# A change to a kernel

A Trainium2 kernel in raw Bass. Each change is traced through the code before it is run; then its result is given, and at the end why.

## The inputs

From the reference program:

~~~python
D_MODEL = 1024
BATCH = 1
SEQ = 512
DEPTH = 2
DEC_BATCH = 8
DEC_SEQ = 4
PAST_LEN = 4096
PAGE_SIZE = 128
N_A_LAYERS = DEPTH // 2
N_B_LAYERS = DEPTH - N_A_LAYERS
GLA_HEADS = 4
GLA_DK = (D_MODEL // 2) // GLA_HEADS
GLA_DV = D_MODEL // GLA_HEADS
GLA_GATE_RANK = 16
GLA_GATE_TEMP = 16.0
GLA_CHUNK = 64
MLA_HEADS = 8
MLA_NOPE = 128
MLA_ROPE = 64
MLA_V = 128
MLA_Q_RANK = 384
MLA_KV_RANK = 256
ROPE_THETA = 10000.0
Q_BLOCK = 128
FFN_DIM = 2816
CONV_W = 3
EPS = 1e-6
kernel_name = 'yoco_gla_mla_convffn_step'
~~~

The reference program's inputs, by name, type and shape:

~~~text
x_prompt: float32 [1, 512, 1024]
x_sample: float32 [8, 4, 1024]
state_gla: float32 [1, 8, 4, 128, 256]
state_ffn_conv: float32 [2, 8, 2, 2816]
cache_ckv: float32 [320, 128, 256]
cache_krope: float32 [320, 128, 64]
page_table: int32 [8, 32]
norm_mix_pre: float32 [2, 1024]
norm_mix_post: float32 [2, 1024]
norm_ffn_pre: float32 [2, 1024]
norm_ffn_post: float32 [2, 1024]
ffn_w_gate: float32 [2, 1024, 2816]
ffn_w_up: float32 [2, 1024, 2816]
ffn_conv_w: float32 [2, 3, 2816]
ffn_conv_b: float32 [2, 2816]
ffn_w_down: float32 [2, 2816, 1024]
gla_w_q: float32 [1, 1024, 512]
gla_w_k: float32 [1, 1024, 512]
gla_w_v: float32 [1, 1024, 1024]
gla_w_gk1: float32 [1, 1024, 16]
gla_w_gk2: float32 [1, 16, 512]
gla_b_gk: float32 [1, 512]
gla_w_r: float32 [1, 1024, 1024]
gla_norm: float32 [1, 256]
gla_w_o: float32 [1, 1024, 1024]
mla_kv_src_norm: float32 [1024]
mla_w_dkv: float32 [1024, 256]
mla_kv_norm: float32 [256]
mla_w_kr: float32 [1024, 64]
mla_w_uk: float32 [256, 8, 128]
mla_w_uv: float32 [256, 8, 128]
mla_w_dq: float32 [1, 1024, 384]
mla_q_norm: float32 [1, 384]
mla_w_uq: float32 [1, 384, 1536]
mla_w_o: float32 [1, 1024, 1024]
~~~

## The kernel

This version passes the check below. Parts that the changes do not touch are left out, as marked.

~~~python
import numpy as np
import concourse.bass as bass
from concourse import mybir
from contextlib import ExitStack
F32 = mybir.dt.float32
F32R = mybir.dt.float32r
U32 = mybir.dt.uint32
I32 = mybir.dt.int32
ALU = mybir.AluOpType
ACT = mybir.ActivationFunctionType
AX = mybir.AxisListType
P = 128
D = 1024
DC = D // P
SEQ, NSEQ, TS = 512, 8, 4
NS = NSEQ * TS
NT = SEQ + NS
# ... lines 18 to 24 left out
H_M, NOPE, ROPE, VD = 8, 128, 64, 128
QR, KVR = 384, 256
QC, KC = QR // P, KVR // P
# ... lines 28 to 33 left out
SCALE = (NOPE + ROPE) ** -0.5
# ... lines 35 to 45 left out
P_G1, P_G2, P_F0A, P_F0B, P_M1, P_UQ, P_UK, P_UV, P_M3, P_F1A, P_F1B, P_END = np.cumsum(
# ... lines 47 to 51 left out
class Steps:
    def __init__(self, eng, sem):
        self.eng, self.sem, self.n, self.i, self.per = eng, sem, 0, None, 0
    def up(self):
        self.n += 1
        return 1
    def now(self):
        return self.n if self.i is None else self.i * self.per + self.n
    def wait(self):
        self.eng.wait_ge(self.sem, self.now())
# ... lines 62 to 67 left out
def trunk_program(nc, io):
    ctx = ExitStack()
    with ctx:
        def sem(name):
            return ctx.enter_context(nc.semaphore(name))
        base = (nc.sbuf_base + 31) // 32 * 32
        top = [0]
        def at(name, off, shape, dt=F32):
            n = 4 * int(np.prod(shape[1:]))
            top[0] = max(top[0], off + n)
            return nc.alloc_sbuf_tensor_at(name, shape, dt, offset=base + off)
# ... lines 79 to 85 left out
        hi_off = pos[0]
# ... lines 87 to 89 left out
        ident = keep("ident", [P, P])
# ... lines 91 to 100 left out
        Z = A0 + 34816
# ... lines 102 to 114 left out
        S = at("S", G, [P, H_G, 2, DV])
# ... lines 116 to 145 left out
        ckf = at("ckf", Z + 34816, [P, KC, NT])
        ck_h = at("ck_h", Z + 39168, [P, KC, SEQ], F32R)
        ck_l = at("ck_l", Z + 43264, [P, KC, SEQ], F32R)
        krf = at("krf", Z + 47360, [P, NT])
        wukt = at("wukt", Z + 49536, [P, H_M, KVR])
        wuvr = at("wuvr", Z + 57728, [P, KC, H_M * VD])
        newmask = at("newmask", Z + 65920, [P, NSEQ, NS])
# ... lines 153 to 160 left out
        cq_l = at("cq_l", Z + 86016, [P, QC, NT], F32R)
        rot = at("rot", Z + 92544, [P, 2, NT])
        rstd_q = at("rstd_q", Z + 96896, [P, 2, HALF])
        pr = at("pr", Z + 68608, [P, 2, SEQ])
        kn = at("kn", Z + 72960, [P, H_M, SEQ])
        vm = at("vm", Z + 89344, [P, 4, H_M * VD])
        pst = at("pst", Z + 105728, [P, 4, 32])
        qabs = at("qabs", Z + 39168, [P, KC, NSEQ, 32])
# ... lines 169 to 184 stand in the diff
        px = ctx.enter_context(nc.psum_tensor("px", [P, 4, 512], F32))
        banks = [lin[:, k, :] for k in range(4)] + [px[:, k, :] for k in range(4)]
        def col(name, k=0, n=1):
            return par[:, PCOL[name] + k:PCOL[name] + k + n]
        raw_ready = [sem("raw_ready0"), sem("raw_ready1")]
        w_hi, w_lo = sem("w_hi"), sem("w_lo")
        w_used = sem("w_used")
        evac = sem("evac")
        mid = sem("mid")
        x_in = [sem(f"x_in{k}") for k in range(4)]
        cst = sem("cst")
        gla_in = sem("gla_in")
        xh_done, xl_done = sem("xh_done"), sem("xl_done")
        sq_done, sq_used = sem("sq_done"), sem("sq_used")
        stat_ps, stat_ln, rstd_done = sem("stat_ps"), sem("stat_ln"), sem("rstd_done")
        t_done, x_done = sem("t_done"), sem("x_done")
        y_out = sem("y_out")
# ... lines 202 to 205 left out
        z_ps, z_free, sp_a, sp_done, b_done, e_done, dl_done, d_done, qkd = (sem(n) for n in (
            "z_ps", "z_free", "sp_a", "sp_done", "b_done", "e_done", "dl_done", "d_done", "qkd"))
        vt_ps, vt_free, silu_done = sem("vt_ps"), sem("vt_free"), sem("silu_done")
        a_ps, kdt_ps, am_done, kdt_done, ds_ps, int0_ps, o_ps, s_upd = (sem(n) for n in (
            "a_ps", "kdt_ps", "am_done", "kdt_done", "ds_ps", "int0_ps", "o_ps", "s_upd"))
        osq, oln, ors, on_done, ot_ps, og_done, oh_done, ol_done = (sem(n) for n in (
            "osq", "oln", "ors", "on_done", "ot_ps", "og_done", "oh_done", "ol_done"))
        qem_done, kdm_done, dss_ps, ss_upd, gla_out, mz = (sem(n) for n in (
            "qem_done", "kdm_done", "dss_ps", "ss_upd", "gla_out", "mz"))
        st_in, st_out = [sem("st_in0"), sem("st_in1")], [sem("st_out0"), sem("st_out1")]
        cs_in, us_done, c_done, gelu_done, g2_done, ah_done, al_done, cb_out, v_step, p_step = (sem(n) for n in (
            "cs_in", "us_done", "c_done", "gelu_done", "g2_done", "ah_done", "al_done", "cb_out", "v_step", "p_step"))
        mla_in, wk_in, ck_norm, ckh_done, ckl_done, cqh_done, cql_done, rot_ps, rot_done, kv_out = (sem(n) for n in (
            "mla_in", "wk_in", "ck_norm", "ckh_done", "ckl_done", "cqh_done", "cql_done", "rot_ps", "rot_done", "kv_out"))
        qa_ps, qa_done, qr_done, ckn_ps, ckn_done = (sem(n) for n in ("qa_ps", "qa_done", "qr_done", "ckn_ps", "ckn_done"))
        sc_ps, mx_done, pe_done, pn_done, pt_ps, pt_done, pv_ps, mh_done, ml_done = (sem(n) for n in (
# ... lines 222 to 230 stand in the diff
        def unit(n):
            i, h = divmod(n, H_G)
            return (i, h, slice(i * P, (i + 1) * P), P) if i < TILES else (i, h, slice(SEQ, NT), NS)
        tile_signal = {}
        for t in range(T_M1):
            tile_signal[t] = (w_used, t + 1 if t < T_F0B else P_F0B + 2 * (t - T_F0B) + 2)
        for t in range(T_M1, T_UQ):
            tile_signal[t] = (w_used, P_M1 + t - T_M1 + 1)
        n_mid = 0
        for t0, t1, p0, per in ((T_UQ, T_UK, P_UQ, 3), (T_UK, T_M3, P_UK, 4)):
            for t in range(t0, t1):
                if (t - t0) % per == per - 1:
                    tile_signal[t] = (w_used, p0 + (t - t0) // per + 1)
                else:
                    n_mid += 1
                    tile_signal[t] = (mid, n_mid)
        for t in range(T_M3, T_END):
            tile_signal[t] = (w_used, P_M3 + t - T_M3 + 1 if t < T_F1B else P_F1B + 2 * (t - T_F1B) + 2)
        def latent(g, j, lo=0, hi=KVR):
            first = j * ROW + (ROPE if j % 2 else 0)
# ... lines 251 to 256 stand in the diff
        @block.sync
        def _(sp_):
            def load_panel(p, src):
                slot = p % 2
                if p >= 2:
                    sp_.wait_ge(w_lo, p - 1)
                sp_.dma_start(w_raw[:, slot, 0:src.shape[-1]], src).then_inc(raw_ready[slot], 16)
            def load_run(src, p0, s0, count):
# ... lines 265 to 276 left out
            sp_.dma_start(ident[:], io["consts"][:, 0:128]).then_inc(cst, 16)
# ... lines 278 to 302 left out
            def ffn_loads(layer, pa, sa, pb):
                load_panel(pa, io["w8"][sa])
                load_panel(pa + 1, io["w8"][sa + 1])
                sp_.wait_ge(w_used, pa)
# ... lines 307 to 316 left out
            sp_.wait_ge(w_used, P_M1)
            for dst, src in ((swap[:], io["consts"][:, 256:384]), (causal[:], io["consts"][:, 552:680]),
                             (newmask[:].rearrange("p a b -> p (a b)"), io["consts"][:, 680:936]),
# ... lines 320 to 328 left out
            load_run(io["w9"], P_UQ, 0, 4)
            sp_.wait_ge(ck_norm, KC)
            sp_.dma_start(io["ckv"], ckf[:]).then_inc(kv_out, 16)
            sp_.wait_ge(rot_done, 3)
            sp_.dma_start(io["krope"], krf[0:ROPE, :]).then_inc(kv_out, 16)
            load_run(io["w8"], P_UK, s8 + 6, 4)
            load_panel(P_M3, io["w8"][s8 + 10])
            load_panel(P_M3 + 1, io["w8"][s8 + 11])
# ... lines 337 to 346 stand in the diff
                    page = sp_.value_load(page_ids[0:1, 4 * g + j:4 * g + j + 1], min_val=0, max_val=io["n_pool"] - 1)
                    cols = slice(0, ROW) if j % 2 else slice(ROPE, ROPE + ROW)
                    sp_.dma_start(pages[k][:, j * ROW:(j + 1) * ROW], io["cache"][page, :, cols]).then_inc(pg_ready[k], 16)
            load_run(io["w8"], P_M3 + 2, s8 + 12, 6)
            ffn_loads(1, P_F1A, s8 + 18, P_F1B)
            sp_.wait_ge(us_done, 2 * FC * 4)
            sp_.dma_start(io["conv_out"][1], cb[:]).then_inc(cb_out, 16)
# ... lines 354 to 360 left out
        def _(pool):
# ... lines 362 to 372 left out
            def residual(event):
                for ch in range(DC):
                    pool.wait_ge(t_done, DC * event + ch + 1)
                    g.tensor_tensor(x[:, ch, :], x[:, ch, :], tb[:, ch % 2, :], ALU.add).then_inc(x_done, 1)
            def ffn(layer, pa, ta):
# ... lines 378 to 381 left out
                def chunk(i, f):
# ... lines 383 to 398 left out
                    g.tensor_tensor(gl[:], gl[:], flat(rstd_x[:]), ALU.mult).then_inc(g2_done, 1)
# ... lines 400 to 430 left out
        def _(act):
            fn = nc.scalar.activation
            def split_hi(p, cols=None):
# ... lines 434 to 436 left out
                if p >= 2:
                    act.wait_ge(w_used, p - 1)
                n = P * chunks_of(p)
                fn(w_h[:, p % 2, 0:n], w_raw[:, p % 2, 0:n], ACT.Copy).then_inc(w_hi, 1)
            def split_hi_at(i, step, p, chunks):
                act.wait_ge(raw_ready[p % 2], i * (8 * step) + 16 * (p // 2 + 1))
                act.wait_ge(w_used, i * step + (p - 1))
                n = P * chunks
                fn(w_h[:, p % 2, 0:n], w_raw[:, p % 2, 0:n], ACT.Copy).then_inc(w_hi, 1)
            def split_x(out, ch, gain, n):
                fn(out[:, ch, :], x[:, ch, :], ACT.Copy, scale=gain).then_inc(xh_done, 1)
            def square(i, src):
                if i >= 2:
                    act.wait_ge(sq_used, i - 1)
                fn(sq[:, i % 2, :], src, ACT.Square).then_inc(sq_done, 1)
            def log_exp_table():
                nc.scalar.preload_act_table_set("natural_log_exp_and_others")
            def rstd(n, width, out):
                act.wait_ge(stat_ps, n + 1)
                fn(out[:], px[:, 0:2, 0:HALF], ACT.Ln, scale=1.0 / width, bias=col("eps")).then_inc(stat_ln, 1)
                act.wait_ge(stat_ln, n + 1)
                fn(out[:], out[:], ACT.Exp, scale=-0.5).then_inc(rstd_done, 1)
# ... lines 459 to 518 left out
            act.wait_ge(w_used, P_G2)
# ... lines 520 to 543 left out
            def ffn(layer, pa, ta, pb, tb_, n_stat):
                f0 = layer * FC
                split_hi_next = lambda k: split_hi(pa + k)
                def chunk(i, f, steady):
# ... lines 548 to 557 left out
                    fn(gl[:], c[:], ACT.Gelu_apprx_tanh).then_inc(gelu_done, 1)
# ... lines 559 to 564 left out
                    fn(out, a_f[:], ACT.Copy).then_inc(ah_done, 1)
# ... lines 566 to 571 left out
                with act.Fori(0, DC // 2 - 1) as i:
                    for m in range(2):
# ... lines 574 to 577 left out
                        fn(sq[:, (i0 + m) % 2, :], y_ffn[:, i * 2 + m, :], ACT.Square).then_inc(sq_done, 1)
# ... lines 579 to 598 left out
            for r in range(KC):
                act.wait_ge(ck_norm, r + 1)
                fn(ck_h[:, r, :], ckf[:, r, 0:SEQ], ACT.Copy).then_inc(ckh_done, 1)
            split_hi(P_M1 + 6)
            for k in range(QC):
                act.wait_ge(evac, T_M1 + 4 + k)
                square(SQ_BASE[6] + k, cq[:, k, :])
                fn(cq_h[:, k, :], cq[:, k, :], ACT.Copy, scale=col("q_norm", k)).then_inc(cqh_done, 1)
# ... lines 607 to 611 left out
            act.wait_ge(w_used, P_M3)
            fn(ckn[:], px[0:NS, 1, 0:KVR], ACT.Copy).then_inc(ckn_done, 1)
            NM = H_M * TILES
# ... lines 615 to 617 left out
            def probs(n):
                h, qb = divmod(n, TILES)
# ... lines 620 to 623 left out
                fn(pr[:, n % 2, 0:keys], banks[n % 3][:, 0:keys], ACT.Exp, scale=SCALE, bias=pst[:, 1, n:n + 1],
                   accum_out=pst[:, 2, n:n + 1]).then_inc(pe_done, 1)
            def probs_turned(n):
                h, qb = divmod(n, TILES)
# ... lines 628 to 630 left out
                fn(pt[:, 0:qb + 1, qb * P:(qb + 1) * P],
                   tr_bank[n % 2][:, 0:(qb + 1) * P].rearrange("p (k t) -> p k t", t=P), ACT.Copy).then_inc(pt_done, 1)
            def head_hi(h):
                act.wait_ge(pv_ps, h + 1)
                fn(xg_h[:, h, 0:SEQ], pv_bank[h % 2][:], ACT.Copy).then_inc(mh_done, 1)
            probs(0)
            for n in range(NM):
                if n + 1 < NM:
                    probs(n + 1)
                if n % TILES == 1 and n > TILES:
# ... lines 641 to 673 stand in the diff
            fn(xg_h[:, :, SEQ:NT], banks[5][:, 0:H_M * NS].rearrange("p (h t) -> p h t", h=H_M), ACT.Copy).then_inc(fin_h, 1)
            split_hi(P_M3)
            split_hi(P_M3 + 1)
            output_squares(P_M3, T_M3, 1, SQ_BASE[7], y_mix)
            rstd(7, D, rstd_y)
            next_input(2, xg_h, ("ffn_pre", DC), SQ_BASE[8], None)
            ffn(1, P_F1A, T_F1A, P_F1B, T_F1B, 8)
        @block.vector
        def _(dve):
            v = nc.vector
            step = Steps(dve, v_step)
# ... lines 685 to 689 left out
            def leave(t, out, scale=None):
                complete(t)
                if scale is None:
                    v.tensor_copy(halves(out), lin2(t)).then_inc(evac, 1)
                else:
                    v.tensor_tensor(halves(out), lin2(t), scale[:], ALU.mult).then_inc(evac, 1)
            def add_square(i, first, n):
# ... lines 697 to 701 left out
                else:
                    dve.wait_ge(sq_used, i)
                    v.tensor_tensor(flat(ssq[:]), flat(ssq[:]), sq[:, i % 2, :], ALU.add).then_inc(sq_used, 1)
            def split_x_lo(h_, l_, ch, gain, n):
                dve.wait_ge(xh_done, n)
                v.scalar_tensor_tensor(out=l_[:, ch, :], in0=x[:, ch, :], scalar=gain, in1=h_[:, ch, :].bitcast(F32),
                                       op0=ALU.mult, op1=ALU.subtract).then_inc(xl_done, 1)
# ... lines 709 to 716 left out
            def gate(h):
# ... lines 718 to 720 left out
                v.tensor_scalar(halves(zb[:]), px[:, 2:4, 0:HALF], col("b_gk", h), None, ALU.add).then_inc(z_free, 1)
                dve.wait_ge(z_free, h + 1)
                dve.wait_ge(sp_done, h + 1)
                v.scalar_tensor_tensor(out=lg[:], in0=zb[:], scalar=0.0, in1=sp[:], op0=ALU.min, op1=ALU.subtract).then_inc(v_step, step.up())
                step.wait()
                if h:
                    dve.wait_ge(e_done, 2 * h)
                v.tensor_tensor_scan(out=bc[:], data0=reset[:], data1=lg[:], initial=0.0, op0=ALU.mult, op1=ALU.add).then_inc(b_done, 1)
# ... lines 729 to 733 left out
            def decay(h):
# ... lines 735 to 737 left out
                v.scalar_tensor_tensor(out=g_q[:, h, :], in0=g_q[:, h, :], scalar=DK ** -0.5, in1=eb[:], op0=ALU.mult, op1=ALU.mult).then_inc(qkd, 1)
                v.tensor_tensor(g_kd[:, h, :], g_k[:, h, :], dd[:], ALU.mult).then_inc(qkd, 1)
                v.tensor_tensor(g_k[:, h, :], g_k[:, h, :], ebi[:], ALU.mult).then_inc(qkd, 1)
# ... lines 741 to 743 left out
            for t in range(P_G2):
                if t == 0:
                    dve.wait_ge(rstd_done, 1)
                    complete(0)
                    v.tensor_tensor(halves(g_gk[:]), lin2(0, RANK), rstd_x[0:RANK], ALU.mult).then_inc(evac, 1)
# ... lines 749 to 778 left out
            def spread_keys(n):
# ... lines 780 to 783 left out
                v.tensor_tensor(kdm[:], banks[1][0:NS, 0:P].unsqueeze(1).to_broadcast([NS, NSEQ, P]),
                                bmask[:].unsqueeze(2).to_broadcast([NS, NSEQ, P]), ALU.mult).then_inc(kdm_done, 1)
            def state_updates(n):
                i, h, tok, w = unit(n)
                if i < TILES:
# ... lines 789 to 791 left out
                    else:
                        dve.wait_ge(s_upd, 2 * (n - H_G) + 2)
                        dve.wait_ge(o_ps, n - H_G + 1)
                        v.scalar_tensor_tensor(out=S[:, h, 1, :], in0=S[:, h, 0, :], scalar=el[:, h, 2 * i:2 * i + 1],
                                               in1=banks[2][:, 0:DV], op0=ALU.mult, op1=ALU.add).then_inc(s_upd, 1)
# ... lines 797 to 864 left out
            def ffn(layer, pa, ta, pb, tb_, n_stat):
# ... lines 866 to 877 left out
                def chunk(i, f):
                    at_f = lambda base_, per: base_ + per * f if i is None else i * per + (base_ + per)
                    chunk_ = f if i is None else i + 1
                    dve.wait_ge(w_used, at_f(pa + 1, 2))
                    if i is not None or f or layer:
                        dve.wait_ge(us_done, at_f(4 * f0, 4))
                    v.tensor_tensor(halves(u[:, 2:2 + NT]), lin2(ta), rstd_x[:], ALU.mult).then_inc(evac, 1)
# ... lines 885 to 888 left out
                    dve.wait_ge(w_used, at_f(pa + 2, 2))
                    dve.wait_ge(g2_done, at_f(f0 + 1, 1))
                    v.tensor_tensor(halves(a_f[:]), halves(gl[:]), lin2(ta + 1), ALU.mult).then_inc(evac, 1)
                    dve.wait_ge(ah_done, at_f(f0 + 1, 1))
                    v.tensor_tensor(a_l[:, chunk_, :], a_f[:], a_h[:, chunk_, :].bitcast(F32), ALU.subtract).then_inc(al_done, 1)
                step.wait()
# ... lines 895 to 900 left out
                def tile(i, m):
                    dve.wait_ge(w_used, pb + 2 * m + 2 if i is None else i * 4 + (pb + 2 * m + 2))
# ... lines 903 to 909 left out
                    else:
                        dve.wait_ge(sq_used, i0 + m if i is None else i * 2 + (i0 + m))
                        v.tensor_tensor(flat(ssq[:]), flat(ssq[:]), sq[:, (i0 + m) % 2, :], ALU.add).then_inc(sq_used, 1)
# ... lines 913 to 920 left out
            def rotate(n, dst):
                dve.wait_ge(rot_ps, n + 1)
                v.tensor_tensor(halves(rot[:, 0, :]), px[:, 2:4, 0:HALF], halves(sin[:]), ALU.mult).then_inc(rot_done, 1)
                v.tensor_tensor(rot[:, 1, :], dst, cos[:], ALU.mult).then_inc(rot_done, 1)
                dve.wait_ge(rot_done, 3 * n + 2)
                v.tensor_tensor(dst, rot[:, 0, :], rot[:, 1, :], ALU.add).then_inc(rot_done, 1)
# ... lines 927 to 937 left out
            for r in range(KC):
                v.scalar_tensor_tensor(out=ckf[:, r, :], in0=ckf[:, r, :], scalar=col("kv_norm", r), in1=flat(rstd_y[:]),
                                       op0=ALU.mult, op1=ALU.mult).then_inc(ck_norm, 1)
            for r in range(KC):
                dve.wait_ge(ckh_done, r + 1)
                dve.wait_ge(ck_norm, r + 1)
                v.tensor_tensor(ck_l[:, r, :], ckf[:, r, 0:SEQ], ck_h[:, r, :].bitcast(F32), ALU.subtract).then_inc(ckl_done, 1)
            dve.wait_ge(mla_in, 16 * 7)
            rotate(0, krf[:])
            for k in range(QC):
# ... lines 948 to 951 left out
                v.scalar_tensor_tensor(out=cq_l[:, k, :], in0=cq[:, k, :], scalar=col("q_norm", k), in1=cq_h[:, k, :].bitcast(F32),
                                       op0=ALU.mult, op1=ALU.subtract).then_inc(cql_done, 1)
# ... lines 954 to 967 left out
            dve.wait_ge(w_used, P_M3)
            dve.wait_ge(qa_ps, 1)
            dve.wait_ge(rot_done, 15)
            for r in range(KC):
                v.tensor_copy(qabs[:, r].rearrange("p b (h t) -> p h b t", t=TS),
                              px[:, 0, r * H_M * NS:(r + 1) * H_M * NS].rearrange("p (h b t) -> p h b t", h=H_M, t=TS)).then_inc(qa_done, 1)
            for to in range(2):
                for odd in range(2):
                    v.tensor_copy(qrs[ROPE * to:ROPE * to + ROPE].rearrange("p b (j e t) -> p j e b t", j=4, t=TS)[:, :, odd],
                                  q[ROPE * odd:ROPE * odd + ROPE, 8:12, SEQ:NT].rearrange("p j (b t) -> p j b t", t=TS)).then_inc(qr_done, 1)
            NM = H_M * TILES
            pv_bank = (banks[5], banks[6])
            def maxima(n):
                h, qb = divmod(n, TILES)
                keys = causal_keys(qb)
                s_ = banks[n % 3]
                dve.wait_ge(sc_ps, n + 1)
                v.tensor_tensor(s_[:, keys - P:keys], s_[:, keys - P:keys], causal[:], ALU.add).then_inc(v_step, step.up())
                step.wait()
                v.reduce_max(pst[:, 0, n:n + 1], s_[:, 0:keys], AX.X).then_inc(v_step, step.up())
                step.wait()
                v.tensor_scalar(pst[:, 1, n:n + 1], pst[:, 0, n:n + 1], -SCALE, None, ALU.mult).then_inc(mx_done, 1)
            def norm_probs(n):
                keys = causal_keys(n % TILES)
                dve.wait_ge(pe_done, n + 1)
                v.reciprocal(pst[:, 3, n:n + 1], pst[:, 2, n:n + 1]).then_inc(v_step, step.up())
                step.wait()
                v.tensor_scalar(pr[:, n % 2, 0:keys], pr[:, n % 2, 0:keys], pst[:, 3, n:n + 1], None, ALU.mult).then_inc(pn_done, 1)
            def head_lo(h):
                dve.wait_ge(mh_done, h + 1)
                v.tensor_tensor(xg_l[:, h, 0:SEQ], pv_bank[h % 2][:], xg_h[:, h, 0:SEQ].bitcast(F32), ALU.subtract).then_inc(ml_done, 1)
            maxima(0)
            for n in range(NM):
                if n + 1 < NM:
                    maxima(n + 1)
                norm_probs(n)
# ... lines 1004 to 1052 stand in the diff
            dve.wait_ge(fin_ps, NSEQ + 3)
            v.reciprocal(fl[:, 1, :], banks[0][:, 0:NSEQ]).then_inc(fin_v, 1)
# ... lines 1055 to 1061 stand in the diff
                v.tensor_copy(olat[:, r].rearrange("p h (b t) -> p b h t", t=TS),
                              banks[4][:, r * NSEQ * NS:(r + 1) * NSEQ * NS].rearrange("p (b h t) -> p b h t", b=NSEQ, t=TS)).then_inc(fin_v, 1)
            dve.wait_ge(fin_ps, NSEQ + 5)
            dve.wait_ge(fin_h, 1)
            v.tensor_tensor(xg_l[:, :, SEQ:NT], banks[5][:, 0:H_M * NS].rearrange("p (h t) -> p h t", h=H_M),
                            xg_h[:, :, SEQ:NT].bitcast(F32), ALU.subtract).then_inc(fin_l, 1)
            output_tiles(T_M3, SQ_BASE[7], 7, y_mix)
            next_input(2, 7, T_F1A, y_mix, ("mix_post", DC), 4, ("ffn_pre", DC), SQ_BASE[8])
# ... lines 1070 to 1073 left out
        def _(pe):
            mm = nc.tensor.matmul
# ... lines 1076 to 1080 left out
            def tile_matmuls(slot, out_set, x_h, x_l, chunks, w0=0, start=True, stop=True, arrive=None):
                n = len(chunks)
                for k, ch in enumerate(chunks):
                    if arrive is not None:
                        pe.wait_ge(xl_done, arrive + k + 1)
                    for m, (w, v) in enumerate(((w_h, x_h), (w_h, x_l), (w_l, x_h))):
                        for half in range(2):
                            last = mm(lin[:, 2 * out_set + half, 0:HALF], w[:, slot, (w0 + k) * P:(w0 + k + 1) * P],
# ... lines 1089 to 1091 left out
            def panel(p, t, x_h, x_l, arrive=None):
                take_panel(p)
                free_set(t)
                tile_matmuls(p % 2, t % 2, x_h, x_l, range(DC), arrive=arrive).then_inc(w_used, 1)
            def stat(n):
# ... lines 1097 to 1100 left out
                mm(px[:, 1, 0:HALF], ones[:], ssq[:, 1, :], start=True, stop=True).then_inc(stat_ps, 1)
            pe.wait_ge(cst, 48)
            for p in range(P_G2):
# ... lines 1104 to 1116 left out
                if 10 <= p <= 17:
# ... lines 1118 to 1123 left out
                    nc.tensor.transpose(px[0:NS, 1, 0:P], vr[:, (9 + n) % 2, SEQ:NT], ident[:]).then_inc(vt_ps, 1)
# ... lines 1125 to 1130 left out
            def intra(n):
# ... lines 1132 to 1135 left out
                mm(banks[0][0:w, 0:w], g_k[:, h, tok], g_q[:, h, tok], start=True, stop=True).then_inc(a_ps, 1)
# ... lines 1137 to 1140 left out
                nc.tensor.transpose(banks[1][0:w, 0:P], g_kd[:, h, tok], ident[:]).then_inc(kdt_ps, 1)
# ... lines 1142 to 1206 left out
            def ffn(layer, pa, ta, pb, tb_, event, n_stat):
# ... lines 1208 to 1211 left out
                with pe.Fori(0, FC - 1) as i:
                    for k in range(2):
                        pe.wait_ge(w_lo, i * 2 + (pa + k + 3))
                        pe.wait_ge(evac, i * 2 + (ta + k + 1))
                        tile_matmuls((pa + k) % 2, (ta + k) % 2, xg_h, xg_l, range(DC)).then_inc(w_used, 1)
                pe.wait_ge(al_done, f0 + FC)
                with pe.Fori(0, DC // 2) as i:
                    for m in range(2):
                        for k in range(2):
# ... lines 1221 to 1223 left out
                            tile_matmuls((pb + k) % 2, (tb_ + m) % 2, a_h, a_l, range(11 * k, 11 * k + 11),
                                         start=k == 0, stop=k == 1).then_inc(w_used, 1)
# ... lines 1226 to 1246 left out
            for k in range(4):
                take_panel(P_UQ + k)
                for j in range(3):
                    t = T_UQ + 3 * k + j
                    free_set(t)
                    tile_matmuls((P_UQ + k) % 2, t % 2, cq_h, cq_l, range(QC), w0=j * QC).then_inc(w_used if j == 2 else mid, 1)
# ... lines 1253 to 1261 left out
            last.then_inc(qa_ps, 1)
            pe.wait_ge(ck_norm, KC)
# ... lines 1264 to 1266 left out
            pe.wait_ge(ckl_done, KC)
            for k in range(2):
                take_panel(P_UK + k)
                for j in range(4):
# ... lines 1271 to 1276 left out
                    last.then_inc(w_used if j == 3 else mid, 1)
            for k in range(2):
                take_panel(P_UV + k)
                for j in range(4):
# ... lines 1281 to 1286 left out
                    last.then_inc(w_used if j == 3 else mid, 1)
            NM = H_M * TILES
# ... lines 1289 to 1291 left out
            pe.wait_ge(qa_done, KC)
            pe.wait_ge(ckn_done, 1)
            pe.wait_ge(rot_done, 15)
            def scores(n):
# ... lines 1296 to 1299 left out
                half = slice(ROPE * (h % 2), ROPE * (h % 2) + ROPE)
                mm(banks[n % 3][:, 0:keys], q[:, h, qb * P:(qb + 1) * P], kn[:, h, 0:keys], start=True, stop=False)
                mm(banks[n % 3][:, 0:keys], q[half, 8 + h // 2, qb * P:(qb + 1) * P], krf[half, 0:keys],
                   start=False, stop=True).then_inc(sc_ps, 1)
            def turn_probs(n):
                h, qb = divmod(n, TILES)
                pe.wait_ge(pn_done, n + 1)
                if n >= 2:
                    pe.wait_ge(pt_done, n - 1)
                for kt in range(qb + 1):
                    last = nc.tensor.transpose(tr_bank[n % 2][:, kt * P:(kt + 1) * P], pr[:, n % 2, kt * P:(kt + 1) * P], ident[:])
                last.then_inc(pt_ps, 1)
            def values(h):
                pe.wait_ge(pt_done, TILES * (h + 1))
                if h >= 2:
                    pe.wait_ge(ml_done, h - 1)
                for kt in range(TILES):
                    last = mm(pv_bank[h % 2][:, kt * P:SEQ], vm[:, kt, h * VD:(h + 1) * VD], pt[:, kt, kt * P:SEQ],
                              start=kt == 0, stop=kt == TILES - 1, skip_group_check=True)
                last.then_inc(pv_ps, 1)
            scores(0)
            scores(1)
            for n in range(NM):
                if n + 2 < NM:
                    scores(n + 2)
                turn_probs(n)
# ... lines 1326 to 1411 stand in the diff
            pe.wait_ge(fin_v, 5)
            mm(banks[0][:, 0:NSEQ], gsum[:], fl[:, 0, :], start=True, stop=True).then_inc(fin_ps, 1)
            pe.wait_ge(fin_v, 8)
            for r in range(KC):
                for b in range(NSEQ):
                    last = mm(banks[4][:, (r * NSEQ + b) * NS:(r * NSEQ + b + 1) * NS], ob[:, b, r * P:(r + 1) * P], sel[:],
                              start=True, stop=True)
            last.then_inc(fin_ps, 1)
            pe.wait_ge(fin_v, 10)
            for h in range(H_M):
                for r in range(KC):
                    last = mm(banks[5][:, h * NS:(h + 1) * NS], wuvr[:, r, h * VD:(h + 1) * VD], olat[:, r, h, :],
                              start=r == 0, stop=r == KC - 1)
            last.then_inc(fin_ps, 1)
            pe.wait_ge(fin_l, 1)
            for k in range(DC):
                panel(P_M3 + k, T_M3 + k, xg_h, xg_l)
            stat(7)
            ffn(1, P_F1A, T_F1A, P_F1B, T_F1B, 4, 8)
_OUTS = [("y_t", (P, DC, NT)), ("gla_p", (P, H_G, DV)), ("gla_s", (H_G, P, NSEQ, DV)),
         ("conv_out", (DEPTH, P, FC, 2 + 2 * NSEQ)), ("ckv", (P, KC, NT)), ("krope", (ROPE, NT))]
# ... lines 1433 to 1451 left out
        both = np.stack([panels(a["ffn_w_gate"][layer]), panels(a["ffn_w_up"][layer])], axis=1)
# ... lines 1453 to 1542 left out
~~~

## The check

Each version is built for the chip and then run in the instruction-level simulator with its race detector on. The run must end, and the outputs must be finite and agree with the reference within bounds. A version can fail by a data race, a semaphore race, a deadlock, NaN or inf, wrong values, a read of memory that it has not written, or a refusal by the build. The simulator fills memory that was never written with NaN and refuses most reads of bytes that still belong to an earlier tile.

## Change 1, to the kernel above

~~~diff
--- before.py
+++ after.py
@@ -169,16 +169,18 @@
         qrs = at("qrs", Z + 41216, [P, NSEQ, 32])
         ckn = at("ckn", Z + 42240, [NS, KVR])
         fl = at("fl", Z + 43264, [P, 8, NSEQ])
+        hl = at("hl", Z + 32256, [P, 4, 2 * NSEQ])
         flt = at("flt", Z + 43520, [NSEQ, 2, P])
         olat = at("olat", Z + 44544, [P, KC, H_M, NS])
         page_ids = at("page_ids", Z + 44544, [1, NSEQ * NPG], I32)
         nm = at("nm", Z + 46592, [P, NS])
         kr_t = at("kr_t", Z + 25600, [P, 2, SEQ])
-        p_t = at("p_t", Z + 29696, [P, 9, P])
+        p_t = at("p_t", Z + 29696, [P, 5, P])
         pg_off = [Z + GROUP * k for k in range(5)] + [Z + 49536] + [Z + 67584 + GROUP * k for k in range(8)]
+        pg_off = [pg_off[5]] + pg_off[:5] + pg_off[7:10] + [pg_off[6]] + pg_off[10:]
         pages = [at(f"pages{k}", o, [P, 4 * ROW]) for k, o in enumerate(pg_off)]
         k_t = at("k_t", hi_off, [P, 4, KC, SEQ])
-        ps = at("ps", hi_off + 16384, [P, 2 * SEQ + NS])
+        ps = at("ps", hi_off + 16384, [P, SEQ + NS])
         ob = at("ob", scr_off, [P, NSEQ, KVR])
         assert base + top[0] <= nc.sbuf_usable_end, (base + top[0], nc.sbuf_usable_end)
         lin = ctx.enter_context(nc.psum_tensor("lin", [P, 4, 512], F32))
@@ -222,9 +224,9 @@
             "sc_ps", "mx_done", "pe_done", "pn_done", "pt_ps", "pt_done", "pv_ps", "mh_done", "ml_done"))
         ids_in = sem("ids_in")
         pg_ready = [sem(f"pg_ready{k}") for k in range(len(pages))]
-        t_ps, ta_done, tv_done, tr_done, qk_ps, sm_done, ex_done, pts_ps, ptsa_done, ptsv_done, pvg_ps, o_done = (sem(n) for n in (
-            "t_ps", "ta_done", "tv_done", "tr_done", "qk_ps", "sm_done", "ex_done", "pts_ps", "ptsa_done", "ptsv_done", "pvg_ps",
-            "o_done"))
+        t_ps, ta_done, tv_done, tr_done, qk_ps, sm_done, ex_done, scale_done, pts_ps, pts_done, ptn_done, pvg_ps, o_done = (
+            sem(n) for n in ("t_ps", "ta_done", "tv_done", "tr_done", "qk_ps", "sm_done", "ex_done", "scale_done", "pts_ps",
+                             "pts_done", "ptn_done", "pvg_ps", "o_done"))
         fin_ps, fin_v, fin_a, fin_h, fin_l = (sem(n) for n in ("fin_ps", "fin_v", "fin_a", "fin_h", "fin_l"))
         NU = 16 + H_G
         TILES = SEQ // P
@@ -251,6 +253,13 @@
             return pages[g % len(pages)][:, first + lo:first + hi]
         def rotary_keys(g, pair):
             return pages[g % len(pages)][:, 2 * pair * ROW + KVR:2 * pair * ROW + KVR + 2 * ROPE]
+        UNITS = 2 * NSEQ
+        k_bank = lambda g, r: banks[2 * (g % 2) + r]
+        r_part = lambda g: banks[4][:, 2 * P * (g % 2):2 * P * (g % 2 + 1)]
+        s_bank, p_bank = banks[5], banks[6]
+        new_scores, new_probs, o_part = banks[7][:, 0:NS], banks[7][0:NS, P:2 * P], banks[7][:, 2 * P:4 * P]
+        def with_new(u):
+            return u + 1 + (u + 1) // 2
         def causal_keys(qb):
             return (qb + 1) * P
         block = ctx.enter_context(nc.Block())
@@ -337,10 +346,15 @@
             sp_.wait_ge(w_used, P_M3)
             sp_.dma_start(page_ids[:], io["page_table"]).then_inc(ids_in, 16)
             sp_.wait_ge(ids_in, 16)
-            sp_.wait_ge(ml_done, H_M)
-            sp_.wait_ge(pt_done, 4 * H_M)
+            sp_.wait_ge(qa_ps, 1)
             for g in range(NSEQ * 8):
                 k = g % len(pages)
+                if g == 1:
+                    sp_.wait_ge(sc_ps, H_M * TILES)
+                    sp_.wait_ge(qr_done, 4)
+                elif g == 9:
+                    sp_.wait_ge(ml_done, H_M)
+                    sp_.wait_ge(pt_done, 4 * H_M)
                 if g >= len(pages):
                     sp_.wait_ge(pvg_ps, g - len(pages) + 1)
                 for j in range(4):
@@ -641,33 +655,41 @@
                     head_hi(n // TILES - 1)
                 probs_turned(n)
             head_hi(H_M - 1)
-            def pages_turned(b, s):
-                for kk in range(4):
-                    g = 8 * b + 4 * s + kk
-                    act.wait_ge(t_ps, 3 * g + 1)
-                    if kk == 0 and g:
-                        act.wait_ge(qk_ps, 3 * b + (1 if s else 0))
-                    if g == 0:
-                        act.wait_ge(w_used, P_M3)
-                    fn(k_t[:, :, 0, kk * P:(kk + 1) * P], banks[0].rearrange("p (j t) -> p j t", j=4), ACT.Copy).then_inc(ta_done, 1)
-            def softmax(b):
-                act.wait_ge(sm_done, b + 1)
-                if b:
-                    act.wait_ge(pts_ps, 3 * b)
-                fn(ps[:, 0:2 * SEQ].rearrange("p (s t) -> p s t", s=2), px[:, 0:2, :], ACT.Exp, scale=SCALE, bias=fl[:, 3, b:b + 1],
-                   accum_out=fl[:, 4, b:b + 1]).then_inc(ex_done, 1)
-                fn(ps[:, 2 * SEQ:2 * SEQ + NS], nm[:], ACT.Exp, scale=SCALE, bias=fl[:, 3, b:b + 1],
-                   accum_out=fl[:, 5, b:b + 1]).then_inc(ex_done, 1)
-            pages_turned(0, 0)
-            for b in range(NSEQ):
-                pages_turned(b, 1)
-                softmax(b)
-                if b + 1 < NSEQ:
-                    pages_turned(b + 1, 0)
-                act.wait_ge(pts_ps, 3 * b + 1)
-                if b:
-                    act.wait_ge(fin_ps, b)
-                fn(p_t[:, 0:4, :], px[:, 2, :].rearrange("p (k t) -> p k t", k=4), ACT.Copy).then_inc(ptsa_done, 1)
+            def pages_turned(g):
+                act.wait_ge(t_ps, 3 * g + 1)
+                if g == 0:
+                    act.wait_ge(w_used, P_M3)
+                elif g % 4 == 0:
+                    act.wait_ge(qk_ps, g // 4)
+                fn(k_t[:, :, 0, (g % 4) * P:(g % 4 + 1) * P], k_bank(g, 0).rearrange("p (j t) -> p j t", j=4), ACT.Copy).then_inc(ta_done, 1)
+                act.wait_ge(t_ps, 3 * g + 3)
+                fn(kr_t[:, :, (g % 4) * P:(g % 4 + 1) * P], r_part(g).rearrange("p (j t) -> p j t", j=2), ACT.Copy).then_inc(tr_done, 1)
+            def page_probs(u):
+                act.wait_ge(sm_done, u + 1)
+                if u:
+                    act.wait_ge(pts_ps, with_new(u - 1))
+                if u % 2:
+                    fn(ps[:, SEQ:SEQ + NS], nm[:], ACT.Exp, scale=SCALE, bias=hl[:, 1, u:u + 1],
+                       accum_out=hl[:, 3, u:u + 1]).then_inc(ex_done, 1)
+                fn(ps[:, 0:SEQ], s_bank, ACT.Exp, scale=SCALE, bias=hl[:, 1, u:u + 1], accum_out=hl[:, 2, u:u + 1]).then_inc(ex_done, 1)
+                if u % 2:
+                    fn(fl[:, 4, u // 2:u // 2 + 1], hl[:, 0, u - 1:u], ACT.Exp, scale=SCALE, bias=hl[:, 1, u:u + 1]).then_inc(scale_done, 1)
+            def page_probs_turned(u):
+                act.wait_ge(pts_ps, with_new(u) - u % 2)
+                if u:
+                    act.wait_ge(pvg_ps, 4 * u)
+                fn(p_t[:, 0:4, :], p_bank.rearrange("p (k t) -> p k t", k=4), ACT.Copy).then_inc(pts_done, 1)
+            for unit_ in range(UNITS):
+                pages_turned(4 * unit_)
+                if unit_:
+                    page_probs(unit_ - 1)
+                pages_turned(4 * unit_ + 1)
+                pages_turned(4 * unit_ + 2)
+                if unit_:
+                    page_probs_turned(unit_ - 1)
+                pages_turned(4 * unit_ + 3)
+            page_probs(UNITS - 1)
+            page_probs_turned(UNITS - 1)
             act.wait_ge(fin_v, 3)
             fn(fl[:, 6, :], fl[:, 6, :], ACT.Exp, scale=SCALE).then_inc(fin_a, 1)
             act.wait_ge(fin_ps, NSEQ + 5)
@@ -1004,49 +1026,69 @@
                 if n % TILES == 2 and n > TILES:
                     head_lo(n // TILES - 1)
             head_lo(H_M - 1)
-            def pages_turned(b, s):
-                for kk in range(4):
-                    g = 8 * b + 4 * s + kk
-                    dve.wait_ge(t_ps, 3 * g + 2)
-                    if kk == 0 and g:
-                        dve.wait_ge(qk_ps, 3 * b + (1 if s else 0))
-                    if g == 0:
-                        dve.wait_ge(w_used, P_M3)
-                    v.tensor_copy(k_t[:, :, 1, kk * P:(kk + 1) * P], banks[1].rearrange("p (j t) -> p j t", j=4)).then_inc(tv_done, 1)
-                    dve.wait_ge(t_ps, 3 * g + 3)
-                    v.tensor_copy(kr_t[:, :, kk * P:(kk + 1) * P], banks[2][:, 0:2 * P].rearrange("p (j t) -> p j t", j=2)).then_inc(tr_done, 1)
-            pages_turned(0, 0)
-            for b in range(NSEQ):
-                pages_turned(b, 1)
-                dve.wait_ge(qk_ps, 3 * b + 3)
+            def pages_turned(g):
+                dve.wait_ge(t_ps, 3 * g + 2)
+                if g == 0:
+                    dve.wait_ge(w_used, P_M3)
+                elif g % 4 == 0:
+                    dve.wait_ge(qk_ps, g // 4)
+                v.tensor_copy(k_t[:, :, 1, (g % 4) * P:(g % 4 + 1) * P], k_bank(g, 1).rearrange("p (j t) -> p j t", j=4)).then_inc(tv_done, 1)
+            def page_maxima(u):
+                b = u // 2
+                dve.wait_ge(qk_ps, u + 1)
+                if u % 2 == 0:
+                    v.reduce_max(hl[:, 0, u:u + 1], s_bank, AX.X).then_inc(v_step, step.up())
+                    step.wait()
+                    v.tensor_scalar(hl[:, 1, u:u + 1], hl[:, 0, u:u + 1], -SCALE, None, ALU.mult).then_inc(sm_done, 1)
+                    return
                 if b:
-                    dve.wait_ge(ex_done, 2 * b)
-                v.tensor_tensor(nm[:], banks[3][:, 0:NS], newmask[:, b, :], ALU.add).then_inc(v_step, step.up())
-                v.reduce_max(fl[:, 0, b:b + 1], px[:, 0:2, :], AX.XY).then_inc(v_step, step.up())
+                    dve.wait_ge(ex_done, with_new(u - 2))
+                v.tensor_tensor(nm[:], new_scores, newmask[:, b, :], ALU.add).then_inc(v_step, step.up())
+                v.reduce_max(fl[:, 0, b:b + 1], s_bank, AX.X).then_inc(v_step, step.up())
                 step.wait()
                 v.reduce_max(fl[:, 1, b:b + 1], nm[:], AX.X).then_inc(v_step, step.up())
                 step.wait()
-                v.tensor_tensor(fl[:, 2, b:b + 1], fl[:, 0, b:b + 1], fl[:, 1, b:b + 1], ALU.max).then_inc(v_step, step.up())
+                v.tensor_scalar(fl[:, 2, b:b + 1], fl[:, 0, b:b + 1], fl[:, 1, b:b + 1], hl[:, 0, u - 1:u], ALU.max, ALU.max).then_inc(v_step, step.up())
                 step.wait()
-                v.tensor_scalar(fl[:, 3, b:b + 1], fl[:, 2, b:b + 1], -SCALE, None, ALU.mult).then_inc(sm_done, 1)
-                if b + 1 < NSEQ:
-                    pages_turned(b + 1, 0)
-                dve.wait_ge(pts_ps, 3 * b + 2)
-                if b:
-                    dve.wait_ge(fin_ps, b)
-                v.tensor_copy(p_t[:, 4:8, :], px[:, 3, :].rearrange("p (k t) -> p k t", k=4)).then_inc(ptsv_done, 1)
-                dve.wait_ge(pts_ps, 3 * b + 3)
-                v.tensor_copy(p_t[0:NS, 8, :], banks[2][0:NS, 0:P]).then_inc(ptsv_done, 1)
+                v.tensor_scalar(hl[:, 1, u:u + 1], fl[:, 2, b:b + 1], -SCALE, None, ALU.mult).then_inc(sm_done, 1)
+            def new_probs_turned(u):
+                dve.wait_ge(pts_ps, with_new(u))
+                if u > 1:
+                    dve.wait_ge(fin_ps, u // 2)
+                v.tensor_copy(p_t[0:NS, 4, :], new_probs).then_inc(ptn_done, 1)
+            def page_outputs(u):
+                b = u // 2
+                if u % 2 == 0:
+                    dve.wait_ge(pvg_ps, 4 * u + 4)
+                    v.tensor_copy(ob[:, b, :], o_part).then_inc(o_done, 1)
+                    return
                 dve.wait_ge(fin_ps, b + 1)
-                v.tensor_copy(ob[:, b, :], banks[3][:, 256:512]).then_inc(o_done, 1)
+                dve.wait_ge(scale_done, b + 1)
+                dve.wait_ge(o_done, u)
+                v.scalar_tensor_tensor(out=ob[:, b, :], in0=ob[:, b, :], scalar=fl[:, 4, b:b + 1], in1=o_part,
+                                       op0=ALU.mult, op1=ALU.add).then_inc(o_done, 1)
+            for unit_ in range(UNITS):
+                for kk in range(3):
+                    pages_turned(4 * unit_ + kk)
+                if unit_ and (unit_ - 1) % 2:
+                    new_probs_turned(unit_ - 1)
+                pages_turned(4 * unit_ + 3)
+                if unit_:
+                    page_outputs(unit_ - 1)
+                page_maxima(unit_)
+            new_probs_turned(UNITS - 1)
+            page_outputs(UNITS - 1)
             dve.wait_ge(fin_ps, NSEQ + 1)
             v.reduce_max(flt[:, 0, 0:NS], banks[0][0:NSEQ, 0:P].rearrange("b (j q) -> b q j", j=4), AX.X).then_inc(fin_v, 1)
             dve.wait_ge(fin_v, 1)
             v.tensor_copy(flt[:, 1, :].rearrange("b (j q) -> b j q", j=4), flt[:, 0, 0:NS].unsqueeze(1).to_broadcast([NSEQ, 4, NS])).then_inc(fin_v, 1)
             dve.wait_ge(fin_ps, NSEQ + 2)
             v.tensor_tensor(fl[:, 6, :], fl[:, 2, :], banks[1][:, 0:NSEQ], ALU.subtract).then_inc(fin_v, 1)
-            dve.wait_ge(ex_done, 2 * NSEQ)
-            v.tensor_tensor(fl[:, 7, :], fl[:, 4, :], fl[:, 5, :], ALU.add).then_inc(fin_v, 1)
+            sums, news = (hl[:, k, :].rearrange("p (b s) -> p b s", s=2) for k in (2, 3))
+            v.tensor_tensor(fl[:, 7, :], fl[:, 4, :], sums[:, :, 0], ALU.mult).then_inc(v_step, step.up())
+            v.tensor_tensor(fl[:, 5, :], sums[:, :, 1], news[:, :, 1], ALU.add).then_inc(v_step, step.up())
+            step.wait()
+            v.tensor_tensor(fl[:, 7, :], fl[:, 7, :], fl[:, 5, :], ALU.add).then_inc(fin_v, 1)
             dve.wait_ge(fin_v, 4)
             dve.wait_ge(fin_a, 1)
             v.tensor_tensor(fl[:, 0, :], fl[:, 7, :], fl[:, 6, :], ALU.mult).then_inc(fin_v, 1)
@@ -1055,7 +1097,7 @@
             dve.wait_ge(fin_v, 6)
             v.tensor_tensor(fl[:, 1, :], fl[:, 1, :], fl[:, 6, :], ALU.mult).then_inc(fin_v, 1)
             dve.wait_ge(fin_v, 7)
-            dve.wait_ge(o_done, NSEQ)
+            dve.wait_ge(o_done, UNITS)
             v.tensor_tensor(ob[:], ob[:], fl[:, 1, :].unsqueeze(2).to_broadcast([P, NSEQ, KVR]), ALU.mult).then_inc(fin_v, 1)
             dve.wait_ge(fin_ps, NSEQ + 4)
             for r in range(KC):
@@ -1326,86 +1368,82 @@
                 if n % TILES == 0 and n:
                     values(n // TILES - 1)
             values(H_M - 1)
-            pe.wait_ge(ml_done, H_M)
             pe.wait_ge(pe_done, NM)
-            pe.wait_ge(qr_done, 4)
-            def turn_pages(b, s):
-                for kk in range(4):
-                    g = 8 * b + 4 * s + kk
-                    pe.wait_ge(pg_ready[g % len(pages)], 64 * (g // len(pages) + 1))
-                    for r in range(KC):
-                        if g:
-                            pe.wait_ge(ta_done if r == 0 else tv_done, g)
-                        for j in range(4):
-                            last = nc.tensor.transpose(banks[r][:, j * P:(j + 1) * P], latent(g, j, r * P, (r + 1) * P), ident[:])
-                        last.then_inc(t_ps, 1)
-                    if g:
-                        pe.wait_ge(tr_done, g)
-                    for j in range(2):
-                        last = nc.tensor.transpose(banks[2][:, j * P:(j + 1) * P], rotary_keys(g, j), ident[:])
+            pe.wait_ge(pt_done, NM)
+            def turn_group(g):
+                pe.wait_ge(pg_ready[g % len(pages)], 64 * (g // len(pages) + 1))
+                for r in range(KC):
+                    if g >= 2:
+                        pe.wait_ge(ta_done if r == 0 else tv_done, g - 1)
+                    for j in range(4):
+                        last = nc.tensor.transpose(k_bank(g, r)[:, j * P:(j + 1) * P], latent(g, j, r * P, (r + 1) * P), ident[:])
                     last.then_inc(t_ps, 1)
-            def score_half(b, s):
-                g = 8 * b + 4 * s + 4
-                pe.wait_ge(ta_done, g)
-                pe.wait_ge(tv_done, g)
-                pe.wait_ge(tr_done, g)
-                if b:
-                    pe.wait_ge(ex_done, 2 * b)
+                if g >= 2:
+                    pe.wait_ge(tr_done, g - 1)
+                for j in range(2):
+                    last = nc.tensor.transpose(r_part(g)[:, j * P:(j + 1) * P], rotary_keys(g, j), ident[:])
+                last.then_inc(t_ps, 1)
+            def score_unit(u):
+                b = u // 2
+                pe.wait_ge(ta_done, 4 * u + 4)
+                pe.wait_ge(tv_done, 4 * u + 4)
+                pe.wait_ge(tr_done, 4 * u + 4)
                 for r in range(KC):
                     for j in range(4):
-                        mm(px[32 * j:32 * j + 32, s, :], qabs[:, r, b, :], k_t[:, j, r, :], start=r == 0, stop=False,
+                        mm(s_bank[32 * j:32 * j + 32, :], qabs[:, r, b, :], k_t[:, j, r, :], start=r == 0, stop=False,
                            tile_position=(0, 32 * j))
                 for j in range(4):
                     row = ROPE * (j % 2)
-                    last = mm(px[32 * j:32 * j + 32, s, :], qrs[row:row + ROPE, b, :], kr_t[row:row + ROPE, j // 2, :],
+                    last = mm(s_bank[32 * j:32 * j + 32, :], qrs[row:row + ROPE, b, :], kr_t[row:row + ROPE, j // 2, :],
                               start=False, stop=True, tile_position=(row, 32 * j))
-                last.then_inc(qk_ps, 1)
-            def score_new(b):
-                if b:
-                    pe.wait_ge(o_done, b)
+                if u % 2 == 0:
+                    last.then_inc(qk_ps, 1)
+                    return
+                pe.wait_ge(o_done, u)
                 for r in range(KC):
                     for j in range(4):
-                        mm(banks[3][32 * j:32 * j + 32, 0:NS], qabs[:, r, b, :], ckf[:, r, SEQ:NT], start=r == 0, stop=False,
+                        mm(new_scores[32 * j:32 * j + 32, :], qabs[:, r, b, :], ckf[:, r, SEQ:NT], start=r == 0, stop=False,
                            tile_position=(0, 32 * j))
                 for j in range(4):
-                    last = mm(banks[3][32 * j:32 * j + 32, 0:NS], qrs[0:ROPE, b, :], krf[0:ROPE, SEQ:NT],
+                    last = mm(new_scores[32 * j:32 * j + 32, :], qrs[0:ROPE, b, :], krf[0:ROPE, SEQ:NT],
                               start=False, stop=True, tile_position=(0, 32 * j))
                 last.then_inc(qk_ps, 1)
-            def attend(b):
-                pe.wait_ge(ex_done, 2 * (b + 1))
-                for s in range(2):
-                    if b:
-                        pe.wait_ge(ptsa_done if s == 0 else ptsv_done, b if s == 0 else 2 * b - 1)
-                    for kk in range(4):
-                        last = nc.tensor.transpose(px[:, 2 + s, kk * P:(kk + 1) * P], ps[:, s * SEQ + kk * P:s * SEQ + (kk + 1) * P],
-                                                   ident[:])
-                    last.then_inc(pts_ps, 1)
-                pe.wait_ge(tr_done, min(8 * b + 12, 64))
-                nc.tensor.transpose(banks[2][0:NS, 0:P], ps[:, 2 * SEQ:2 * SEQ + NS], ident[:]).then_inc(pts_ps, 1)
-                for s in range(2):
-                    pe.wait_ge(ptsa_done if s == 0 else ptsv_done, b + 1 if s == 0 else 2 * b + 1)
-                    for kk in range(4):
-                        g = 8 * b + 4 * s + kk
-                        for j in range(4):
-                            last = mm(banks[3][32 * j:32 * j + 32, 256:512], p_t[:, 4 * s + kk, 32 * j:32 * j + 32],
-                                      latent(g, j), start=s == 0 and kk == 0, stop=False,
-                                      tile_position=(0, 32 * j))
-                        last.then_inc(pvg_ps, 1)
-                pe.wait_ge(ptsv_done, 2 * b + 2)
-                for j in range(4):
-                    last = mm(banks[3][32 * j:32 * j + 32, 256:512], p_t[0:NS, 8, 32 * j:32 * j + 32], ckn[:],
-                              start=False, stop=True, tile_position=(0, 32 * j))
-                last.then_inc(fin_ps, 1)
-            turn_pages(0, 0)
-            for b in range(NSEQ):
-                score_half(b, 0)
-                turn_pages(b, 1)
-                score_half(b, 1)
-                score_new(b)
-                if b + 1 < NSEQ:
-                    turn_pages(b + 1, 0)
-                attend(b)
-            pe.wait_ge(sm_done, NSEQ)
+            def turn_page_probs(u):
+                pe.wait_ge(ex_done, with_new(u))
+                for kk in range(4):
+                    last = nc.tensor.transpose(p_bank[:, kk * P:(kk + 1) * P], ps[:, kk * P:(kk + 1) * P], ident[:])
+                last.then_inc(pts_ps, 1)
+                if u % 2:
+                    nc.tensor.transpose(new_probs, ps[:, SEQ:SEQ + NS], ident[:]).then_inc(pts_ps, 1)
+            def page_values(u):
+                pe.wait_ge(pts_done, u + 1)
+                if u:
+                    pe.wait_ge(o_done, u)
+                for kk in range(4):
+                    for j in range(4):
+                        last = mm(o_part[32 * j:32 * j + 32, :], p_t[:, kk, 32 * j:32 * j + 32], latent(4 * u + kk, j),
+                                  start=kk == 0, stop=kk == 3 and u % 2 == 0, tile_position=(0, 32 * j))
+                    last.then_inc(pvg_ps, 1)
+                if u % 2:
+                    pe.wait_ge(ptn_done, u // 2 + 1)
+                    for j in range(4):
+                        last = mm(o_part[32 * j:32 * j + 32, :], p_t[0:NS, 4, 32 * j:32 * j + 32], ckn[:],
+                                  start=False, stop=True, tile_position=(0, 32 * j))
+                    last.then_inc(fin_ps, 1)
+            for unit_ in range(UNITS):
+                for kk in range(3):
+                    turn_group(4 * unit_ + kk)
+                if unit_:
+                    turn_page_probs(unit_ - 1)
+                turn_group(4 * unit_ + 3)
+                if unit_:
+                    page_values(unit_ - 1)
+                else:
+                    pe.wait_ge(ml_done, H_M)
+                    pe.wait_ge(qr_done, 4)
+                score_unit(unit_)
+            turn_page_probs(UNITS - 1)
+            page_values(UNITS - 1)
             nc.tensor.transpose(banks[0][0:NSEQ, 0:P], fl[:, 2, :], ident[:]).then_inc(fin_ps, 1)
             pe.wait_ge(fin_v, 2)
             nc.tensor.transpose(banks[1][:, 0:NSEQ], flt[:, 1, :], ident[0:NSEQ, 0:NSEQ]).then_inc(fin_ps, 1)
~~~

### Trace

1. Hunks in order.
- Hunk 1: adds `hl` at Z+32256, shrinks `p_t` to 5 chunks and `ps` to SEQ+NS, permutes `pg_off`.
- Hunk 2: adds `scale_done`, `pts_done`, `ptn_done`; drops `ptsa_done`, `ptsv_done`.
- Hunk 3: bank map: `k_bank` 0 to 3, `r_part` halves of bank 4, `s_bank` 5, `p_bank` 6, and `new_scores`, `new_probs`, `o_part` in bank 7.
- Hunk 4: sync loads group 0 after `qa_ps`, group 1 after `sc_ps`/`qr_done`, group 9 after `ml_done`/`pt_done`.
- Hunks 5 to 8: ACT, DVE and PE loops rebuilt on 16 units of 4 groups; `o_done` total 16; waits `ex_done, 2 * NSEQ` and `sm_done, NSEQ` removed.

2. SBUF layout. `p_t` is 5×128×4 = 2560 bytes, from Z+29696 to Z+32256. `hl` is 256 bytes, to Z+32512, inside the old `p_t` range. ROW and GROUP are defined in lines left out. From `rotary_keys`, ROW is 320 and a group is 5120 bytes, which matches 5×5120 = 25600, the start of `kr_t`. No growth.

3. Early page loads. Slot 0 is Z+49536, over `wukt`. Its PE readers lie in lines left out, ending in `last.then_inc(qa_ps, 1)`, and sync waits `qa_ps, 1`. Slots 1 to 5 cover Z to Z+25600; the place of `q` is left out, and the waits `sc_ps` 32 and `qr_done` 4 follow its printed readers. Slots 6 to 8 cover Z+72704 to Z+88064, over `kn` (72960 to 89344), last read in `scores`, behind `sc_ps` 32. Slot 6 also starts below 72960; `pr` ends at 68608+4096 = 72704, so it is clear. The place of `pt` is left out. Slot 9 (Z+67584, over `pr`) and slots 10 to 13 (over `vm`, `pst`) load from g = 9, after `ml_done` 8 and `pt_done` 32. Those waits close them.

4. Banks at the hand-over from the prompt part. Banks 0 to 2 are freed by `pe_done, NM`. `tr_bank` is defined in lines left out, and `pt_done, NM` covers its ACT reads. Banks 5 and 6 are first written in `score_unit(0)` and later, after `ml_done, H_M`.

5. `k_bank` reuse. Group g writes banks 2(g%2)+r after `ta_done`/`tv_done` reach g−1, meaning the copy of group g−2 is done. For g=2 it needs 1 and for g=63 it needs 62. The other parity uses other banks, so no bank is shared in flight.

6. `r_part`. `banks[4][:, 2 * P * (g % 2):2 * P * (g % 2 + 1)]` gives columns 0:256 for even g and 256:512 for odd g, on all 128 partitions of one bank. PE waits only `if g >= 2: pe.wait_ge(tr_done, g - 1)`. ACT reads `r_part(g)` after `t_ps, 3 * g + 3`.
- g=0: PE writes columns 0:256 and `t_ps` reaches 3. ACT may start its read.
- g=1: PE waits `pg_ready[1]` alone, writes banks 2 and 3, then columns 256:512 of bank 4 with no wait on `tr_done`.
- g=30: PE needs `tr_done` 29, the read of group 28. The read of group 29 may be in flight.
Is the PE write of group g ordered against the ACT read of group g−1? Inside a unit the calls `turn_group(4u)`, `(4u+1)`, `(4u+2)` follow each other directly. The `ta_done` wait at g−1 covers only the first copy of group g−2. Only at g%4 = 0 does `score_unit` (`tr_done, 4 * u + 4`) close the gap. The Trainium skill, "PSUM — Partial Sum Buffer", states that two engines on one bank and quadrant collide even at disjoint columns, and that the guard must go by bank. The old code waited `tr_done, g` before each write of its bank. Here nothing orders the pair, first at g=1 against the read of g=0: a PSUM bank conflict.

7. Bank 7 in even units. PE `page_values(u)` waits `o_done, u`, writes `o_part`, and DVE reads after `pvg_ps, 4 * u + 4`. `score_unit(1)` writes `new_scores` after `o_done, 1`, the DVE copy of unit 0. Ordered.

8. Bank 7 in odd units. DVE reads `new_scores` in `page_maxima(1)`, then raises `sm_done` 2 behind step waits; ACT raises `ex_done` 3, and PE writes `new_probs` only after that. DVE reads `new_probs` at `pts_ps` 3. PE `page_values(1)` begins writing `o_part` after `pts_done, 2` and `o_done, 1`. ACT raises `pts_done` 2 after `pts_ps, with_new(1) - 1` = 2. The wait `ptn_done` stands only after the 16 matmuls. In between, `turn_group(4u+3)` waits `tv_done` g−1, which counts DVE copies placed before `new_probs_turned`. So the PE write of `o_part` and the DVE read of `new_probs` on partitions 0 to 31 of bank 7 are unordered: a second conflict, first met at unit 1.

9. `s_bank` and `p_bank`. `score_unit(u)` lost its `ex_done` wait, but `turn_page_probs(u-1)` earlier on PE waits `ex_done, with_new(u-1)`: 1, 3, 4, 6, up to 24. That equals the counts raised by ACT, and it follows the DVE maxima through `sm_done`. `p_bank` is rewritten after `page_values(u-1)` waited `pts_done, u`. Both hold.

10. SBUF reuse. `k_t` and `kr_t` at g%4 = 0 wait `qk_ps, g // 4`, one increment per unit. `ps` waits `pts_ps, with_new(u - 1)`. `p_t[:, 0:4]` waits `pvg_ps, 4 * u`. `p_t[0:NS, 4]` waits `fin_ps, u // 2`. `nm` waits `ex_done, with_new(u - 2)`. `news[:, :, 1]` reads only odd columns, which `hl[:, 3, u]` writes.

11. Deadlock walk, unit 1. PE group 4 needs `ta_done` 3, which is available. ACT group 4 needs `qk_ps` 1, raised before. `page_probs(0)` needs `sm_done` 1, which DVE raises before its group 4. PE group 6 needs `ta_done` 5 and `tr_done` 5, from ACT group 4. `score_unit(1)` needs `o_done` 1, from `page_outputs(0)` at `pvg_ps` 4. Sync at g=14 needs `pvg_ps` 1, which comes long before PE needs that page. No cycle appears; totals are `o_done` 16, `fin_ps` 8, `pvg_ps` 64.

12. Arithmetic and tail. The odd unit uses the max over both halves and the new keys; the first half is scaled by exp(SCALE·(m0 − m)) in `ob` and in `fl[:, 7]`, which is the correct merge. The first `start=True` matmul of each odd unit's `o_part` group follows the closed `new_scores` group, and the `new_probs` transpose precedes it. The PE read of `fl[:, 2, :]` follows `ex_done` 24, which follows `sm_done` 16. The DVE reads of `hl` follow `fin_ps` and `scale_done` 8. The pointer scalars in the double max are both fp32 SBUF.

13. Weighing. The counts, values and operands hold. Two PSUM pairs lack any semaphore order on every schedule: bank 4 from group 1 on (step 6) and bank 7 from unit 1 on (step 8). The bytes are disjoint, so a detector that goes by address alone would let the version pass; the check names bank conflicts as races. The forecast is a data race, met first on bank 4.

Verdict before the run: it fails with a data race (chance of passing: 30 in 100).

### Result

The version failed with a data race.

~~~text
PsumBankConflict: PSUM bank conflict (core 0): Activation READ(px) and the earlier PE WRITE(px) both use PSUM bank 4, partitions 0-31, and nothing orders them: the earlier instruction is PE instruction #5862 and engine Activation is only synchronized with PE instructions through #5852.
Prior Instruction I-12149 :  PE Matmult out=[dt.float32@px_set+384:[[2048, 128], [1, 128]]] in=[dt.float32@ident_54_set:[[128, 128], [1, 128]], dt.float32@pages1_145_set+896:[[1280, 128], [1, 128]]] start_tensor_calc=True stop_tensor_calc=True is_transpose=True tile_size=(128, 128) tile_position=(0, 0)  update:S[t_ps]++1
Current Instruction I-5716 : ACT Activation wait:S[t_ps]>=3 out=[dt.float32@kr_t_142_set:[[1024, 128], [512, 2], [1, 128]]] in=[dt.float32@px_set:[[2048, 128], [1, 256]], 0, 1, 0] func=ActivationFunctionType.Copy  update:S[tr_done]++1
~~~

## Trying a fix

Step 6: I-12149, the PE transpose of `pages1` into `px` bank 4 (#5862), meets the Activation read I-5716, synchronized only through #5852. The repair makes PE await the preceding group's `tr_done`. Step 8's bank 7 pair needs its `ptn_done` wait before the matmuls; both are mended.

~~~diff
--- before.py
+++ after.py
@@ -1379,6 +1379,6 @@
                         last = nc.tensor.transpose(k_bank(g, r)[:, j * P:(j + 1) * P], latent(g, j, r * P, (r + 1) * P), ident[:])
                     last.then_inc(t_ps, 1)
-                if g >= 2:
-                    pe.wait_ge(tr_done, g - 1)
+                if g:
+                    pe.wait_ge(tr_done, g)
                 for j in range(2):
                     last = nc.tensor.transpose(r_part(g)[:, j * P:(j + 1) * P], rotary_keys(g, j), ident[:])
@@ -1418,4 +1418,6 @@
             def page_values(u):
                 pe.wait_ge(pts_done, u + 1)
+                if u % 2:
+                    pe.wait_ge(ptn_done, u // 2 + 1)
                 if u:
                     pe.wait_ge(o_done, u)
@@ -1426,5 +1428,4 @@
                     last.then_inc(pvg_ps, 1)
                 if u % 2:
-                    pe.wait_ge(ptn_done, u // 2 + 1)
                     for j in range(4):
                         last = mm(o_part[32 * j:32 * j + 32, :], p_t[0:NS, 4, 32 * j:32 * j + 32], ckn[:],
~~~

Before group g writes bank 4, ACT's g earlier reads are complete; before an odd unit writes `o_part`, DVE has read `new_probs`. ACT reaches `tr_done` g needing only earlier PE groups and DVE maxima, and `new_probs_turned` needs only `turn_page_probs` and older sums, so no cycle appears. Layout and totals are unchanged. The remaining risk is a hidden conflict in the new SBUF placement, whose neighbours are partly left out. Chance of passing: 85 in 100.

The patched version passed the check.

The run confirms that no conflict is left on bank 4 or 7 in the simulator; no chip ran it. The `tr_done` wait cures the reported pair and gives up the overlap of one group's rotary copy with the next group's rotary transposes. The moved `ptn_done` wait is not proven by a run of its own. The forecast's "needing only earlier PE groups and DVE maxima" is too narrow: ACT also waits `qk_ps`, `pts_ps` and `pvg_ps`, which earlier PE work raises.

## Why change 1 failed

The rule that decides the case is from the Trainium skill, "PSUM — Partial Sum Buffer": two engines on one bank and quadrant collide even at disjoint columns. The kernel before the change was protected by `pe.wait_ge(tr_done, g)` before every rotary write after that of group 0. By that page a chip would be harmed when the accesses overlap: an error status and wrong read data.

The trace in hindsight. Step 6 decided it, but its sentence that the old code waited `tr_done, g` before each write of its bank is too wide: the rotary write of group 0 had no such wait, and the transpose of the new keys' probabilities into bank 2 waited `tr_done, min(8 * b + 12, 64)`. The result settles the doubt in step 13: for this PSUM pair of two engines the detector goes by bank, not by address. The clause "the check names bank conflicts as races" in that step is not borne out by the printed check, which lists data races and semaphore races without mentioning banks; the result shows that a bank conflict counts as a data race. The conflict of step 8 was not reported by the first run, and the patched version orders that pair, so no run showed it by itself. Steps 2, 3 and 4 rested on left-out lines (ROW, GROUP, `q`, `pt`, `tr_bank`); the row of 1280 elements for `pages1` confirms ROW as 320.

To carry over. When a change puts several buffers in column ranges of one PSUM bank, check that any two accesses by different engines to the same bank and 32-partition quadrant are ordered, not only those to the same columns. Disjoint columns in one quadrant give no protection.
